# A change to a kernel

A Trainium2 kernel in Tile for eight cores. Each change is traced through the code before it is run; then its result is given, and at the end why.

## The inputs

From the reference program:

~~~python
D_MODEL = 1024
BATCH = 1
SEQ = 1024
DEPTH = 2
GRID_W = 64
N_EVEN = (DEPTH + 1) // 2
N_ODD = DEPTH // 2
EPS = 1e-6
DA_HEADS = 4
DA_HEAD_DIM = 64
DA_WIDTH = DA_HEADS * 2 * DA_HEAD_DIM
Q_BLOCK = 128
T5_BUCKETS = 32
T5_MAX_DIST = 128
LRU_WIDTH = D_MODEL // 2
LRU_BLOCKS = 8
LRU_BLOCK = LRU_WIDTH // LRU_BLOCKS
CONV_W = 4
CONV_PAD = (2, 1)
LRU_C = 8.0
EVEN_IN = 4 * DA_WIDTH + 2 * LRU_WIDTH
EVEN_MIX = DA_WIDTH + LRU_WIDTH
NA_HEADS = 16
NA_HEAD_DIM = 64
NA_WIDTH = NA_HEADS * NA_HEAD_DIM
NA_WIN_R = 8
NA_WIN_C = 16
ODD_IN = 4 * NA_WIDTH
kernel_name = "hybrid_diffattn_rglru_natten_encoder"
_drawn_inputs = setup_float32
def setup_float32(seed: int = 0) -> dict:
    key = jax.random.key(0)
    ks = jax.random.split(key, 24)
    f32 = jnp.float32
    D = D_MODEL
    nrm = lambda k, shape, s: jax.random.normal(k, shape, f32) * s
    a0 = jax.random.uniform(ks[16], (N_EVEN, 2, LRU_WIDTH), f32, 0.9, 0.999)
    p0 = a0 ** (1.0 / LRU_C)
    lru_lambda = jnp.log(p0) - jnp.log1p(-p0)
    return {
        "x": nrm(ks[0], (BATCH, SEQ, D), 1.0),
        "c": nrm(ks[1], (BATCH, D), 1.0),
        "ada_w": nrm(ks[2], (DEPTH, D, 3 * D), 0.5 * D ** -0.5),
        "ada_b": nrm(ks[3], (DEPTH, 3 * D), 0.01),
        "norm_g": 1.0 + nrm(ks[4], (DEPTH, D), 0.02),
        "final_g": 1.0 + nrm(ks[5], (D,), 0.02),
        "t5_table": nrm(ks[6], (DA_HEADS, T5_BUCKETS), 0.5),
        "even_w_in": nrm(ks[7], (N_EVEN, D, EVEN_IN), D ** -0.5),
        "even_w_out": nrm(ks[8], (N_EVEN, EVEN_MIX, D), EVEN_MIX ** -0.5),
        "da_lam": nrm(ks[9], (N_EVEN, 4, DA_HEAD_DIM), 0.1),
        "da_subln_g": 1.0 + nrm(ks[10], (N_EVEN, 2 * DA_HEAD_DIM), 0.02),
        "lru_conv_w": nrm(ks[11], (N_EVEN, CONV_W, LRU_WIDTH), CONV_W ** -0.5),
        "lru_conv_b": nrm(ks[12], (N_EVEN, LRU_WIDTH), 0.01),
        "lru_w_a": nrm(ks[13], (N_EVEN, 2, LRU_BLOCKS, LRU_BLOCK, LRU_BLOCK), LRU_BLOCK ** -0.5),
        "lru_b_a": nrm(ks[14], (N_EVEN, 2, LRU_WIDTH), 0.01),
        "lru_w_x": nrm(ks[15], (N_EVEN, 2, LRU_BLOCKS, LRU_BLOCK, LRU_BLOCK), LRU_BLOCK ** -0.5),
        "lru_b_x": nrm(ks[17], (N_EVEN, 2, LRU_WIDTH), 0.01),
        "lru_lambda": lru_lambda,
        "odd_w_in": nrm(ks[18], (N_ODD, D, ODD_IN), D ** -0.5),
        "odd_w_out": nrm(ks[19], (N_ODD, NA_WIDTH, D), NA_WIDTH ** -0.5),
        "na_rpb": nrm(ks[20], (N_ODD, NA_HEADS, 2 * NA_WIN_R - 1, 2 * NA_WIN_C - 1), 0.3),
    }
def setup_float32(seed=0):
    import zlib
    import numpy as np
    out = dict(_drawn_inputs(seed))
    spreads = {}
    factors = {'norm_g': 5.652,
     't5_table': 6.088,
     'da_lam': 8.0,
     'da_subln_g': 8.0,
     'lru_conv_b': 4.292,
     'lru_b_a': 8.0,
     'lru_b_x': 8.0,
     'na_rpb': 7.455}
    for name, (base, spread) in spreads.items():
        noise = np.random.default_rng([zlib.crc32(name.encode()), seed]).standard_normal(out[name].shape)
        drawn = base * np.exp(spread * noise) if base else spread * noise
        out[name] = __import__('jax').numpy.asarray(drawn.astype(out[name].dtype))
    for name, factor in factors.items():
        out[name] = (out[name] * factor).astype(out[name].dtype)
    return out
def setup_inputs():
    return {k: jnp.asarray(v).astype(jnp.bfloat16) for k, v in setup_float32(0).items()}
~~~

## The kernel

This version passes the check below.

~~~python
import numpy as np
import ml_dtypes
import concourse.bass as bass
from concourse import mybir
from concourse.libnrt import PhysicalAddress
from concourse.replica_groups import get_dma_mask_from_physical, logical_to_physical_core_id
BF = mybir.dt.bfloat16
HF = mybir.dt.float16
F32 = mybir.dt.float32
A = mybir.AluOpType
AF = mybir.ActivationFunctionType
X = mybir.AxisListType.X
ALL = ("core_a", "core_b", "hbm")
GROUPS = [list(range(8))]
EPS = 1e-6
NEG = -1.0e30
def input_shard_spec():
    return {
        "x": (None, ALL, None),
        "ada_w": (None, None, ALL),
        "ada_b": (None, ALL),
        "lru_conv_w": (None, None, ALL),
        "lru_conv_b": (None, ALL),
        "lru_w_a": (None, None, ALL, None, None),
        "lru_w_x": (None, None, ALL, None, None),
        "lru_b_a": (None, None, ALL),
        "lru_b_x": (None, None, ALL),
        "lru_lambda": (None, None, ALL),
    }
def _bucket(rel):
    nb, max_exact = 16, 8
    n = np.abs(rel)
    nf = np.maximum(n, 1).astype(np.float32)
    large = max_exact + (
        np.log(nf / np.float32(max_exact)) / np.float32(np.log(128 / max_exact)) * np.float32(nb - max_exact)
    ).astype(np.int32)
    large = np.minimum(large, nb - 1)
    return np.where(rel > 0, nb, 0) + np.where(n < max_exact, n, large)
def _constants():
    bf = ml_dtypes.bfloat16
    onehot = np.zeros((32, 2048), np.float32)
    rel = np.arange(2047) - 1023
    onehot[_bucket(rel), np.arange(2047)] = 1.0
    p = 127 - np.arange(128)
    rl, c = p // 16, p % 16
    masks = []
    for rh in range(2):
        r = 8 * rh + rl
        rs = np.clip(r - 4, 0, 8)
        kr = 4 * rh + np.arange(12)
        rok = (kr[None] >= rs[:, None]) & (kr[None] < rs[:, None] + 8)
        for cb, c0, w in ((0, 8, 24), (1, 0, 32), (3, 0, 24)):
            qc = 16 * cb + c
            st = np.clip(qc - 8, 0, 48)
            kc = 16 * cb - 8 + c0 + np.arange(w)
            cok = (kc[None] >= st[:, None]) & (kc[None] < st[:, None] + 16)
            masks.append(np.where(rok[:, :, None] & cok[:, None, :], 0.0, NEG).reshape(128, -1))
    ident = np.eye(128, dtype=np.float32)
    packed = np.concatenate([ident, ident[::-1]], axis=1)
    return onehot.astype(bf), packed.astype(np.float16), np.concatenate(masks, axis=1).astype(bf)
def kernel(tc, ins, outs):
    _body(tc, ins, outs, None)
def _body(tc, ins, outs, dbg):
    nc = tc.nc
    with (
        tc.sbuf_pool(name="sb", bufs=1) as sb,
        tc.sbuf_pool(name="wk", bufs=2) as wk,
        tc.psum_pool(name="ps", bufs=2) as ps,
        tc.tile_pool(name="dr", bufs=1, space=bass.MemoryType.DRAM) as dr,
    ):
        E = mybir.EngineType
        with tc.manual_schedule(engines={E.PE, E.Activation}):
            _emit(tc, nc, ins, outs, sb, wk, ps, dr, dbg or (lambda *a: None))
def _emit(tc, nc, ins, outs, sb, wk, ps, dr, dbg):
    oh_np, pk_np, mk_np = _constants()
    oh_d = nc.inline_tensor(oh_np, name="c_onehot")
    pk_d = nc.inline_tensor(pk_np, name="c_packed")
    mk_d = nc.inline_tensor(mk_np, name="c_masks")
    SYNC = mybir.DependencyInfo(mybir.DependencyClass.Sync, mybir.DependencyReason.DATA)
    def pp(shape, dt=F32, name="pp"):
        return ps.tile(shape, dt, name=name, tag="pp", bufs=2)
    def ps2(shape, dt=F32, name="S"):
        return ps.tile(shape, dt, name=name, tag="S", bufs=2)
    def ps1(shape, dt=F32, name="PT"):
        return ps.tile(shape, dt, name=name, tag="PT", bufs=2)
    def load(out, in_, gate=None, eng=None):
        d = (eng or nc.sync).dma_start(out=out, in_=in_)
        if gate is not None:
            tc.add_manual_dep(d.ins, gate.ins.name, SYNC)
        return d
    def warm(n):
        w = ps1([128, 512], name="warm")
        for _ in range(n):
            nc.tensor.matmul(w[:], lhsT=onesb[:], rhs=xrow[:, 0:512], start=True, stop=True)
    nc.scalar.preload_act_table_set("exp_and_others")
    xrow = sb.tile([128, 1024], BF, name="xrow")
    load(xrow[:], ins["x"][0])
    vra = sb.tile([30, 128], BF, name="vra")
    vrb = sb.tile([10, 128], BF, name="vrb")
    nc.vector.memset(vrb[:], 0.0)
    wab = sb.tile([128, 2, 128], BF, name="wab")
    nc.vector.memset(wab[:], 0.0)
    load(vra[0:8, :], ins["c"][0].rearrange("(r f) -> r f", f=128), eng=nc.scalar)
    pk = sb.tile([128, 256], HF, name="pk")
    load(pk[:], pk_d[:, :])
    ident = pk[:, 0:128]
    flip = pk[:, 128:256]
    ada0 = sb.tile([128, 8, 384], BF, name="ada0", tag="ada0")
    ada0_src = ins["ada_w"][0].rearrange("(k p) f -> p k f", p=128)
    load(ada0[:, 0:4], ada0_src[:, 0:4])
    load(vra[8:24, :], ins["norm_g"][:, :].rearrange("l (r f) -> (l r) f", f=128), eng=nc.scalar)
    load(ada0[:, 4:8], ada0_src[:, 4:8])
    load(vra[24:30, :], ins["ada_b"][:, :].rearrange("l (r f) -> (l r) f", f=128), eng=nc.scalar)
    dalam = sb.tile([128, 4, 64], BF, name="dalam")
    load(vrb[2:6, 0:64], ins["lru_conv_w"][0], eng=nc.gpsimd)
    for d in range(2):
        sl = slice(d * 64, (d + 1) * 64)
        load(vrb[1:2, sl], ins["lru_conv_b"][0:1, :], eng=nc.gpsimd)
    load(vrb[7:8, :], ins["lru_b_a"][0].rearrange("d c -> (d c)").unsqueeze(0), eng=nc.gpsimd)
    load(vrb[8:9, :], ins["lru_b_x"][0].rearrange("d c -> (d c)").unsqueeze(0), eng=nc.gpsimd)
    pid_sp = nc.sync.partition_id()
    h_sp = pid_sp // 2
    m_sp = pid_sp % 2
    W0 = sb.tile([128, 8, 640], BF, name="W0", tag="W0")
    win0 = ins["even_w_in"][0].rearrange("(k p) (j c) -> p k j c", p=128, c=512)
    def load_w0(j, gate=None):
        load(W0[:, :, j * 128:(j + 1) * 128], win0[:, :, j, bass.ds(h_sp * 128, 128)], gate)
    t5c = sb.tile([32, 1], BF, name="t5c")
    onehot = sb.tile([32, 2048], BF, name="onehot", tag="oh")
    load(t5c[:], ins["t5_table"][bass.ds(h_sp, 1), :].rearrange("o b -> b o"))
    load(onehot[:], oh_d[:, :])
    load_w0(1)
    load(W0[:, :, 512:576], win0[:, :, 4, bass.ds(pid_sp * 64, 64)])
    load(W0[:, :, 576:640], win0[:, :, 5, bass.ds(pid_sp * 64, 64)])
    mhalf = sb.tile([128, 8], F32, name="mhalf")
    nc.vector.memset(mhalf[:], -0.5)
    mone = sb.tile([128, 1], F32, name="mone")
    nc.vector.memset(mone[:], -1.0)
    ones = sb.tile([128, 128], HF, name="ones")
    nc.vector.memset(ones[:], 1.0)
    onesb = sb.tile([128, 128], BF, name="onesb")
    nc.vector.memset(onesb[:], 1.0)
    cst = sb.tile([128, 3], F32, name="cst")
    nc.vector.memset(cst[:, 0:1], 1.0)
    nc.vector.memset(cst[:, 1:2], float(np.log(0.25)))
    nc.vector.memset(cst[:, 2:3], EPS)
    xpad = sb.tile([64, 1027], HF, name="xpad")
    nc.vector.memset(xpad[:, 0:2], 0.0)
    nc.vector.memset(xpad[:, 1026:1027], 0.0)
    RP = 768
    rz = sb.tile([2, RP], BF, name="rz")
    nc.vector.memset(rz[:], 0.0)
    def rstd_col(ssq, n, cols, name):
        ms = wk.tile([128, cols], F32, name=name + "_ms", tag="rs_ms")
        nc.vector.tensor_scalar(ms[:], ssq, 1.0 / n, EPS, A.mult, A.add)
        r = wk.tile([128, cols], F32, name=name, tag="rs_r")
        nc.gpsimd.tensor_tensor(r[:], ms[:], mhalf[:, 0:cols], A.pow)
        return r
    junk = sb.tile([128, 1024], BF, name="junk")
    identb = sb.tile([128, 128], BF, name="identb")
    nc.vector.tensor_copy(identb[:], ident)
    ssq0 = wk.tile([128, 2], F32, name="ssq0")
    nc.scalar.activation(junk[:, 0:512], xrow[:, 0:512], AF.Square, accum_out=ssq0[:, 0:1])
    load(vrb[9:10, :], ins["lru_lambda"][0].rearrange("d c -> (d c)").unsqueeze(0), eng=nc.scalar)
    load(vrb[0:1, :], ins["da_subln_g"][0:1, :], eng=nc.scalar)
    load(dalam[:].rearrange("p a b -> p (a b)"),
         ins["da_lam"][:, :, :].rearrange("o a b -> o (a b)").to_broadcast([128, 256]), eng=nc.scalar)
    junk2 = sb.tile([128, 512], BF, name="junk2")
    nc.vector.tensor_tensor_reduce(junk2[:], xrow[:, 512:1024], xrow[:, 512:1024], 1.0, 0.0, A.mult, A.add,
                                   accum_out=ssq0[:, 1:2])
    sst = wk.tile([128, 1], F32, name="sst")
    nc.vector.tensor_tensor(sst[:], ssq0[:, 0:1], ssq0[:, 1:2], A.add)
    r0 = rstd_col(sst[:], 1024, 1, "rstd0")
    pv = pp([128, 30], BF, name="pv")
    nc.tensor.transpose(pv[:], vra[:], identb[0:30, 0:30])
    vc = sb.tile([128, 30], F32, name="vc")
    nc.vector.tensor_copy(vc[:], pv[:])
    th = wk.tile([128, 8], F32, name="th")
    nc.scalar.activation(th[:], vc[:, 0:8], AF.Tanh, scale=0.5)
    xh = sb.tile([128, 1024], HF, name="xh", tag="xh")
    for q in range(2):
        nc.vector.tensor_scalar(xh[:, q * 512:(q + 1) * 512], xrow[:, q * 512:(q + 1) * 512], r0[:], None, A.mult)
    cact = sb.tile([128, 8, 2], BF, name="cact")
    def c_act():
        nc.vector.scalar_tensor_tensor(th[:], th[:], 1.0, vc[:, 0:8], A.add, A.mult)
        nc.vector.tensor_scalar(th[:], th[:], 0.5, None, A.mult)
        nc.vector.tensor_copy(cact[:, :, 0], th[:])
        nc.vector.tensor_tensor(cact[:, :, 1], th[:], cact[:, :, 0], A.subtract)
    def mods_mm(l, ada):
        pm = (pp if l == 0 else ps1)([128, 3, 2], name="pm")
        for b in range(3):
            for k in range(8):
                nc.tensor.matmul(pm[:, b, :], lhsT=ada[:, k, b * 128:(b + 1) * 128], rhs=cact[:, k, :],
                                 start=(k == 0), stop=(k == 7))
        return pm
    def mods_sum(l, pm):
        mod = sb.tile([128, 3], F32, name=f"mod{l}")
        nc.vector.tensor_tensor(mod[:], pm[:, :, 0], vc[:, 24 + 3 * l:27 + 3 * l], A.add)
        nc.vector.tensor_tensor(mod[:], pm[:, :, 1], mod[:], A.add)
        return mod
    def amul_of(l, modall):
        mf = modall[:].rearrange("p a b -> p (a b)")
        amul = sb.tile([128, 8], F32, name=f"amul{l}")
        nc.vector.scalar_tensor_tensor(amul[:], mf[:, 8:16], 1.0, vc[:, 8 + 8 * l:16 + 8 * l], A.add, A.mult)
        return mf, amul
    hs0 = sb.tile([128, 2, 8, 64], HF, name="hs0", tag="hs")
    hT = sb.tile([128, 2, 8, 512], HF, name="hT", tag="hbuf")
    modall0 = sb.tile([128, 8, 3], F32, name="modall0")
    with tc.collective(replica_groups=GROUPS, shared_outs=[hT[:], modall0[:]], sems=3) as cc:
        xps = []
        for q in range(2):
            xp = pp([128, 4, 128], HF, name="xhT")
            for k in range(4):
                kk = 4 * q + k
                nc.tensor.transpose(xp[:, k, :], xh[:, kk * 128:(kk + 1) * 128], ident)
            xps.append(xp)
        for c in range(2):
            for q in range(2):
                dst = hs0[:, c, 4 * q:4 * q + 4, :].rearrange("p k (r t) -> p k r t", r=2)
                src = xps[q][:].rearrange("p k (r c t) -> p c k r t", r=2, c=2)[:, c]
                if q == 0:
                    sent = nc.vector.tensor_copy(dst, src)
                else:
                    nc.scalar.copy(dst, src)
        c_act()
        def bc(c):
            return cc.remote_dma_broadcast_einops(hT[:, c], hs0[:, c].rearrange("p k t -> p (k t)"), remote_sem=cc.sems[c],
                                                  repeat="R p f -> S p R f")
        incs = [bc(0)]
        mod0 = mods_sum(0, mods_mm(0, ada0))
        inc2 = cc.remote_dma_broadcast_einops(modall0[:], mod0[:], remote_sem=cc.sems[2], repeat="R p f -> S p R f")
        incs.append(bc(1))
        cc.wait_inc(cc.sems[0], incs[0], acquire=[hT[:, 0]])
        cc.wait_inc(cc.sems[2], inc2, acquire=[modall0[:]])
        cc.wait_inc(cc.sems[1], incs[1], acquire=[hT[:, 1]])
    load_w0(0, sent)
    load_w0(3, sent)
    for d in range(2):
        sl = slice(d * 64, (d + 1) * 64)
        load(wab[sl, 0, sl], ins["lru_w_a"][0, d, 0])
        load(wab[sl, 1, sl], ins["lru_w_x"][0, d, 0])
    pvb = ps1([128, 10], BF, name="pvb")
    nc.tensor.transpose(pvb[:], vrb[:], identb[0:10, 0:10])
    vb = sb.tile([128, 10], F32, name="vb")
    nc.vector.tensor_copy(vb[:], pvb[:])
    ls = wk.tile([128, 2], F32, name="ls")
    for d in range(2):
        nc.vector.tensor_tensor_reduce(junk[:, 0:64], dalam[:, 2 * d, :], dalam[:, 2 * d + 1, :], 1.0, 0.0, A.mult, A.add,
                                       accum_out=ls[:, d:d + 1])
    hb = sb.tile([128, 2], F32, name="hb")
    nc.vector.tensor_scalar(hb[:], vb[:, 7:9], 0.5, None, A.mult)
    subl = sb.tile([128, 1], F32, name="subl")
    nc.vector.tensor_scalar(subl[:], vb[:, 0:1], 0.4, None, A.mult)
    dw = sb.tile([64, 4, 64], HF, name="dw")
    for j in range(4):
        nc.vector.tensor_scalar(dw[:, j, :], ident[0:64, 0:64], vb[0:64, 2 + j:3 + j], None, A.mult)
    nc.scalar.preload_act_table_set("natural_log_exp_and_others")
    le = wk.tile([128, 2], F32, name="le")
    nc.scalar.activation(le[:], ls[:], AF.Exp)
    spa = wk.tile([128, 1], F32, name="spa")
    nc.vector.tensor_scalar(spa[:], vb[:, 9:10], -1.0, None, A.mult)
    nc.vector.tensor_tensor(spa[:], spa[:], vb[:, 9:10], A.min)
    spt = wk.tile([128, 1], F32, name="spt")
    nc.scalar.activation(spt[:], spa[:], AF.Exp)
    spl = wk.tile([128, 1], F32, name="spl")
    nc.scalar.activation(spl[:], spt[:], AF.Ln, bias=cst[:, 0:1])
    nc.scalar.preload_act_table_set("exp_and_others")
    neglam = sb.tile([128, 1], F32, name="neglam")
    nc.vector.scalar_tensor_tensor(neglam[:], le[:, 1:2], -0.2, le[:, 0:1], A.add, A.subtract)
    spm = wk.tile([128, 1], F32, name="spm")
    nc.vector.tensor_scalar(spm[:], vb[:, 9:10], 0.0, None, A.min)
    sp4 = sb.tile([128, 2], F32, name="sp4")
    nc.vector.tensor_tensor(spl[:], spl[:], spm[:], A.subtract)
    nc.vector.tensor_scalar(sp4[:, 0:1], spl[:], -4.0, None, A.mult)
    nc.vector.tensor_scalar(sp4[:, 1:2], spl[:], -8.0, None, A.mult)
    pt5 = ps1([128, 16], name="pt5")
    for q in range(16):
        nc.tensor.matmul(pt5[:, q:q + 1], lhsT=onehot[:, q::16], rhs=t5c[:], start=True, stop=True)
    trow = sb.tile([128, 16], BF, name="trow")
    nc.vector.tensor_copy(trow[:], pt5[:])
    td = dr.tile([1, 2112], BF, name="td")
    load(td[0:1, bass.ds(m_sp * 64, 2048)].rearrange("o (p q) -> (o p) q", q=16), trow[:])
    xTp = ps2([128, 8, 128], BF, name="xTp")
    for k in range(8):
        nc.tensor.transpose(xTp[:, k, :], xrow[:, k * 128:(k + 1) * 128], identb[:])
    xT = sb.tile([128, 8, 128], BF, name="xT")
    nc.scalar.copy(xT[:], xTp[:])
    warm(8)
    mf0, amul0 = amul_of(0, modall0)
    aff = []
    def affine(c):
        for k in range(8):
            t = hT[:, c, :, k * 64:(k + 1) * 64]
            aff.append(nc.vector.tensor_scalar(t, t, amul0[:, k:k + 1], mf0[:, k:k + 1], A.mult, A.add))
    def proj(c, wsl, tag=pp):
        p = tag([128, 512], name="pj")
        for k in range(8):
            nc.tensor.matmul(p[:].rearrange("p (r t) -> p r t", t=64), lhsT=W0[:, k, wsl],
                             rhs=hT[:, c, :, k * 64:(k + 1) * 64], start=(k == 0), stop=(k == 7))
        return p
    pid_pe = nc.tensor.partition_id()
    m_pe = pid_pe % 2
    hTm = hT[:].rearrange("p c r (k m t) -> p c r k m t", m=2, t=32)
    def proj_m(c, wsl, tag=pp):
        p = tag([128, 256], name="pj")
        for k in range(8):
            nc.tensor.matmul(p[:].rearrange("p (r t) -> p r t", t=32), lhsT=W0[:, k, wsl],
                             rhs=hTm[:, c, :, k, bass.ds(m_pe, 1), :], start=(k == 0), stop=(k == 7))
        return p
    kT = sb.tile([128, 16, 2, 32], HF, name="kT")
    vT = sb.tile([128, 16, 2, 32], HF, name="vT")
    qT = sb.tile([128, 4, 128], HF, name="qT")
    sga = sb.tile([128, 512], HF, name="sga")
    tga = sb.tile([128, 512], F32, name="tga", tag="tga")
    sgb = sb.tile([128, 16, 2, 32], HF, name="sgb")
    tgb = sb.tile([128, 16, 2, 32], F32, name="tgb", tag="ta")
    def proj_k(c):
        p = proj(c, slice(128, 256))
        nc.scalar.copy(kT[:, :, c, :], p[:].rearrange("p (r t) -> p r t", t=32))
    pvs = {}
    def proj_v(c):
        pvs[c] = proj(c, slice(256, 384))
    def proj_vc(c):
        nc.vector.tensor_copy(vT[:, :, c, :], pvs[c][:].rearrange("p (r t) -> p r t", t=32))
    def proj_q(c):
        p = proj_m(c, slice(0, 128))
        nc.vector.tensor_scalar(qT[:, 2 * c:2 * c + 2, ::-1], p[:].rearrange("p (b i) -> p b i", i=128), 0.125, None, A.mult)
    def proj_ga(c):
        sl = slice(c * 256, (c + 1) * 256)
        p = proj_m(c, slice(384, 512))
        nc.scalar.activation(tga[:, sl], p[:], AF.Tanh, scale=0.5)
        nc.vector.scalar_tensor_tensor(sga[:, sl], tga[:, sl], 1.0, p[:], A.add, A.mult)
    def proj_xg(c):
        p = proj(c, slice(512, 640))
        pr = p[:].rearrange("p (r t) -> p r t", t=32)
        nc.vector.tensor_copy(xpad[:, 2:1026].rearrange("p (r c t) -> p r c t", c=2, t=32)[:, :, c, :], pr[0:64])
        nc.scalar.activation(tgb[64:128, :, c, :], pr[64:128], AF.Tanh, scale=0.5)
        nc.vector.scalar_tensor_tensor(sgb[64:128, :, c, :], tgb[64:128, :, c, :], 1.0, pr[64:128], A.add, A.mult)
    st = {}
    def att_S(b):
        tiles = []
        for mm in range(2):
            S = ps2([128, 1024])
            lo, hi = mm * 64, (mm + 1) * 64
            for n in range(2):
                nc.tensor.matmul(S[:, n * 512:(n + 1) * 512], lhsT=qT[lo:hi, b, :],
                                 rhs=kT[lo:hi].rearrange("p a b c -> p (a b c)")[:, n * 512:(n + 1) * 512],
                                 start=True, stop=True)
            tiles.append(S)
        st[b] = dict(S=tiles, nS=[], nmx=[], P=[], sm=[], D=[])
    def att_ttr(b, mm):
        nS = wk.tile([128, 1024], F32, name="nS", tag="nS")
        nmx = wk.tile([128, 1], F32, name="nmx", tag="nmx", bufs=6)
        x0 = 544 - 512 * (b % 2) - 32 * (b // 2)
        nc.vector.tensor_tensor_reduce(nS[:], st[b]["S"][mm][:], G[:, x0:x0 + 1024], -1.0, 3.0e38, A.add, A.min,
                                       accum_out=nmx[:])
        st[b]["nS"].append(nS)
        st[b]["nmx"].append(nmx)
    def att_exp(b, mm):
        P = wk.tile([128, 1024], HF, name="P", tag="P", bufs=4)
        sm = wk.tile([128, 1], F32, name="sm", tag="sm", bufs=6)
        nc.scalar.activation(P[:], st[b]["nS"][mm][:], AF.Exp, bias=st[b]["nmx"][mm][:], scale=-1.0, accum_out=sm[:])
        st[b]["P"].append(P)
        st[b]["sm"].append(sm)
    def att_D(b, mm, eng=None):
        eng = eng or nc.vector
        rr = wk.tile([128, 1], F32, name="rr", tag="rr", bufs=6)
        nc.vector.reciprocal(rr[:], st[b]["sm"][mm][:])
        D = wk.tile([128, 128], HF, name="D", tag="D", bufs=6)
        if mm == 0:
            eng.tensor_scalar(D[:], flip, rr[:], None, A.mult)
        else:
            eng.tensor_scalar(D[:], flip, rr[:], neglam[:], A.mult, A.mult)
        st[b]["D"].append(D)
    def att_PT(b):
        st[b]["pt"] = []
        for q in range(2):
            pt = ps1([128, 4, 128], name="pt")
            for j in range(4):
                kb = 4 * q + j
                for mm in range(2):
                    nc.tensor.matmul(pt[:, j, :], lhsT=st[b]["P"][mm][:, kb * 128:(kb + 1) * 128], rhs=st[b]["D"][mm][:],
                                     start=(mm == 0), stop=(mm == 1))
            st[b]["pt"].append(pt)
        st[b]["PT"] = wk.tile([128, 8, 128], HF, name="PTs", tag="PTs", bufs=4)
    def att_PTc(b, q, copy):
        copy(st[b]["PT"][:, 4 * q:4 * q + 4, :], st[b]["pt"][q][:])
    def att_AV(b):
        O = pp([128, 128], name="O")
        for kb in range(8):
            nc.tensor.matmul(O[:], lhsT=st[b]["PT"][:, kb, :], rhs=V[:, kb, :], start=(kb == 0), stop=(kb == 7))
        st[b]["O"] = O
    def att_norm(b):
        O = st[b]["O"]
        osq = wk.tile([128, 128], F32, name="osq")
        oss = wk.tile([128, 1], F32, name="oss")
        nc.scalar.activation(osq[:], O[:], AF.Square, accum_out=oss[:])
        nc.scalar.activation(oss[:], oss[:], AF.Ln, bias=cst[:, 2:3], scale=1.0 / 128)
        nc.scalar.activation(oss[:], oss[:], AF.Exp, scale=-0.5)
        On = wk.tile([128, 128], HF, name="On")
        nc.scalar.mul(On[:], O[:], oss[:])
        st[b]["On"] = On
    def att_out(b):
        OT = ps1([128, 128], HF, name="OT")
        nc.tensor.transpose(OT[:], st[b]["On"][:], ident)
        c, g = b // 2, b % 2
        nc.vector.scalar_tensor_tensor(asends[c][:, 4 * g:4 * g + 4, :].rearrange("p a b -> p (a b)"), OT[:], subl[:],
                                       sga[:, b * 128:(b + 1) * 128], A.mult, A.mult)
    asends = [sb.tile([128, 8, 32], HF, name=f"asend{c}") for c in range(2)]
    G = sb.tile([128, 1568], BF, name="G")
    load(rz[:, 132:132 + 465], ins["na_rpb"][0].rearrange("h a b -> h (a b)")[bass.ds(pid_sp * 2, 2), :])
    rpd = dr.tile([2, RP], BF, name="rpd")
    load(rpd[:], rz[:], eng=nc.gpsimd)
    affine(0)
    wo1h = []
    def load_wo1(q, t, gate):
        w = sb.tile([128, 4, 1024], BF, name=f"wo1{q}", tag=t)
        load(w[:], ins["odd_w_out"][0, q * 512:(q + 1) * 512, :].rearrange("(r p) f -> p r f", p=128), gate)
        wo1h.append(w)
    load_wo1(1, "wo1b", aff[0])
    for j in range(4):
        load(G[32 * j:32 * (j + 1), :], bass.AP(td[:].tensor, 64 + 128 * j, [[1, 32], [1, 1568]]))
    proj_k(0)
    proj_xg(0)
    proj_q(0)
    proj_ga(0)
    affine(1)
    gate = aff[8]
    load_w0(2, gate)
    ada1 = sb.tile([128, 8, 384], BF, name="ada1", tag="ada1")
    load(ada1[:], ins["ada_w"][1].rearrange("(k p) f -> p k f", p=128), gate)
    wo0b = sb.tile([128, 4, 1024], BF, name="wo0b", tag="wo0b")
    wb_src = ins["even_w_out"][0, 512:1024, :].rearrange("(r two p) f -> two p r f", p=64, two=2)
    load(wo0b[64:128], wb_src[0], gate)
    load(wo0b[0:64], wb_src[1], gate)
    wo0a = sb.tile([128, 4, 1024], BF, name="wo0a", tag="ada0")
    load(wo0a[:], ins["even_w_out"][0, 0:512, :].rearrange("(h p) f -> p h f", p=128), gate)
    G1 = sb.tile([128, 2, 500], BF, name="G1")
    mk = sb.tile([128, 1920], BF, name="mk", tag="oh")
    load(mk[:], mk_d[:, :], gate)
    fgb = sb.tile([128, 512], BF, name="fgb")
    for n in range(2):
        load(fgb[64 * n:64 * n + 64, :], ins["final_g"][512 * n:512 * n + 512].unsqueeze(0).to_broadcast([64, 512]), gate)
    for rl in range(8):
        load(G1[16 * rl:16 * rl + 16], bass.AP(rpd[:].tensor, 31 * rl, [[1, 16], [RP, 2], [1, 500]]), eng=nc.gpsimd)
    proj_xg(1)
    proj_k(1)
    xc = sb.tile([128, 1024], HF, name="xc")
    for n in range(2):
        p = ps1([128, 512], name="pcv")
        for j in range(4):
            nc.tensor.matmul(p[0:64, :], lhsT=dw[:, j, :], rhs=xpad[:, n * 512 + j:n * 512 + j + 512],
                             start=(j == 0), stop=(j == 3))
            s0 = 1023 - n * 512 + j
            src = xpad[:, s0 - 511:s0 + 1]
            rev = bass.AP(src.tensor, src.offset + 511, [src.ap[0], [-1, 512]])
            nc.tensor.matmul(p[64:128, :], lhsT=dw[:, j, :], rhs=rev, start=(j == 0), stop=(j == 3))
        nc.scalar.activation(xc[:, n * 512:(n + 1) * 512], p[:], AF.Identity, bias=vb[:, 1:2])
    proj_q(1)
    att_S(0)
    att_ttr(0, 0)
    att_ttr(0, 1)
    ta = sb.tile([128, 1024], F32, name="ta", tag="ta")
    tx = sb.tile([128, 1024], F32, name="tx", tag="tx")
    for n in range(2):
        sl = slice(n * 512, (n + 1) * 512)
        p = ps1([128, 512], name="pz")
        nc.tensor.matmul(p[:], lhsT=wab[:, 0, :], rhs=xc[:, sl], start=True, stop=True)
        nc.scalar.activation(ta[:, sl], p[:], AF.Tanh, bias=hb[:, 0:1], scale=0.5)
        p = ps1([128, 512], name="pz")
        nc.tensor.matmul(p[:], lhsT=wab[:, 1, :], rhs=xc[:, sl], start=True, stop=True)
        nc.scalar.activation(tx[:, sl], p[:], AF.Tanh, bias=hb[:, 1:2], scale=0.5)
    proj_ga(1)
    bj = sb.tile([128, 6], F32, name="bj")
    q1 = sb.tile([128, 4, 256], HF, name="q1")
    k1 = sb.tile([128, 16, 2, 32], HF, name="k1")
    v1 = sb.tile([128, 16, 2, 32], HF, name="v1")
    sg1 = sb.tile([128, 16, 2, 32], HF, name="sg1")
    tg1 = sb.tile([128, 16, 2, 32], HF, name="tg1", tag="tx")
    def proj1(c, j, mid=None):
        p = pp([128, 512], name="pj1")
        for k in range(8):
            if k == 4 and mid is not None:
                mid()
            nc.tensor.matmul(p[:].rearrange("p (r t) -> p r t", t=64), lhsT=W1[:, k, j, :],
                             rhs=h1[:, c, :, k * 64:(k + 1) * 64], start=(k == 0), stop=(k == 7))
        pr = p[:].rearrange("p (r t) -> p r t", t=32)
        if j == 0:
            q1b = q1[:]
            q1r = bass.AP(q1b.tensor, q1b.offset + 512 * c + 255, [q1b.ap[0], [-16, 16], [256, 2], [-1, 16]])
            nc.scalar.activation(q1r, pr.rearrange("p r (b t) -> p r b t", t=16), AF.Identity, bias=bj[:, 4:5], scale=0.125)
        elif j == 1:
            nc.scalar.activation(k1[:, :, c, :], pr, AF.Identity, bias=bj[:, 1:2])
        elif j == 2 and c == 0:
            nc.vector.tensor_scalar(v1[:, :, c, :], pr, bj[:, 2:3], None, A.add)
        elif j == 2:
            nc.scalar.activation(v1[:, :, c, :], pr, AF.Identity, bias=bj[:, 2:3])
        else:
            zgs[c] = wk.tile([128, 16, 32], HF, name="zg", bufs=1)
            if c == 0:
                nc.vector.tensor_scalar(zgs[c][:], pr, bj[:, 3:4], None, A.add)
            else:
                nc.scalar.activation(zgs[c][:], pr, AF.Identity, bias=bj[:, 3:4])
            nc.scalar.activation(tg1[:, :, c, :], zgs[c][:], AF.Tanh, scale=0.5)
    k1g = k1[:].rearrange("p r c t -> p r (c t)")
    v1g = v1[:].rearrange("p r c t -> p r (c t)")
    sg1g = sg1[:].rearrange("p r c t -> p r (c t)")
    zgs = {}
    def na_sg(c):
        nc.vector.scalar_tensor_tensor(sg1[:, :, c, :], tg1[:, :, c, :], 1.0, zgs[c][:], A.add, A.mult)
    def lru_tail():
        for n in range(2):
            p = pp([128, 512], name="ph")
            nc.tensor.matmul(p[64:128, :], lhsT=ident[:, 0:64], rhs=hh[:, n * 512:(n + 1) * 512], start=True, stop=False)
            s0 = 1023 - n * 512
            src = hh[:, s0 - 511:s0 + 1]
            rev = bass.AP(src.tensor, src.offset + 511, [src.ap[0], [-1, 512]])
            nc.tensor.matmul(p[64:128, :], lhsT=ident[:, 64:128], rhs=rev, start=False, stop=True)
            nc.vector.tensor_tensor(bsend[64:128, n * 512:(n + 1) * 512], p[64:128, :],
                                    sgb[64:128].rearrange("p a b c -> p (a b c)")[:, n * 512:(n + 1) * 512], A.mult)
    att_S(1)
    pm1 = mods_mm(1, ada1)
    aa = sb.tile([128, 1024], F32, name="aa", tag="aa")
    a2 = sb.tile([128, 1024], F32, name="a2", tag="sq")
    uu = sb.tile([128, 1024], F32, name="uu", tag="uu")
    mu = sb.tile([128, 1024], F32, name="mu", tag="mu")
    hh = sb.tile([128, 1024], HF, name="hh")
    V = sb.tile([128, 8, 128], HF, name="V")
    vTf = vT[:].rearrange("p a b c -> p (a b c)")
    bsend = sb.tile([128, 1024], HF, name="bsend")
    mixb = sb.tile([128, 8, 128], HF, name="mixb")
    mixas = [sb.tile([128, 8, 32], HF, name=f"mixa{c}") for c in range(2)]
    modall1 = sb.tile([128, 8, 3], F32, name="modall1")
    mixc = sb.tile([128, 4, 128], HF, name="mixc")
    W1 = sb.tile([128, 8, 4, 128], BF, name="W1", tag="ada1")
    win1 = ins["odd_w_in"][0].rearrange("(k p) (j c) -> p k j c", p=128, c=1024)
    x1T = sb.tile([128, 2, 8, 64], F32, name="x1T", tag="sq")
    x1b = sb.tile([128, 2, 8, 64], HF, name="x1b", tag="xh")
    hs1 = sb.tile([128, 2, 8, 64], HF, name="hs1", tag="hs")
    h1 = sb.tile([128, 2, 8, 512], HF, name="h1", tag="hbuf")
    wo1 = []
    Bm = [[[None] * 3 for _ in range(2)] for _ in range(2)]
    def mask(hh_, rh, ty):
        c0, w = ((8, 24), (0, 32), (0, 24))[ty]
        mo = rh * 960 + (0, 288, 672)[ty]
        bt = sb.tile([128, 12, w], BF, name=f"bm{hh_}{rh}{ty}")
        y0 = 124 - 124 * rh + c0
        src = G1[:, hh_, y0:y0 + 372 - 31 + w]
        src = bass.AP(src.tensor, src.offset, [src.ap[0], [31, 12], [1, w]])
        nc.vector.tensor_tensor(bt[:], src, mk[:, mo:mo + 12 * w].rearrange("p (a b) -> p a b", b=w), A.add)
        Bm[hh_][rh][ty] = bt
    dg = sb.tile([128, 8, 128], HF, name="dg", tag="xh2")
    gb = sb.tile([128, 1024], BF, name="gb")
    def gate1():
        p = ps2([128, 2, 512], name="pg")
        for n in range(2):
            nc.tensor.matmul(p[:, n], lhsT=ones[:], rhs=dg[:, 4 * n:4 * n + 4, :].rearrange("p a b -> p (a b)"),
                             start=True, stop=True)
        nc.scalar.copy(gb[:], p[:].rearrange("p a b -> p (a b)"))
    mid = tc.manual_schedule(engines={mybir.EngineType.DVE})
    mid.__enter__()
    midp = tc.manual_schedule(engines={mybir.EngineType.Pool})
    midp.__enter__()
    for j in (1, 0, 2, 3):
        load(W1[:, :, j, :], win1[:, :, j, bass.ds(pid_sp * 128, 128)])
    nc.gpsimd.tensor_scalar(tx[:], tx[:], 1.0, None, A.add)
    nc.gpsimd.tensor_tensor(uu[:], tx[:], xc[:], A.mult)
    att_ttr(1, 0)
    att_ttr(1, 1)
    att_exp(0, 0)
    att_exp(0, 1)
    nc.scalar.activation(aa[:], ta[:], AF.Exp, bias=sp4[:, 0:1], scale=sp4[:, 0:1])
    nc.gpsimd.tensor_tensor(a2[:], aa[:], aa[:], A.mult)
    att_D(0, 0)
    att_D(0, 1)
    mod1 = mods_sum(1, pm1)
    proj_v(0)
    att_S(2)
    proj_vc(0)
    att_exp(1, 0)
    att_PT(0)
    proj_v(1)
    att_D(1, 0)
    att_ttr(2, 0)
    att_exp(1, 1)
    att_D(1, 1)
    att_PTc(0, 0, nc.scalar.copy)
    att_PTc(0, 1, nc.vector.tensor_copy)
    nc.scalar.preload_act_table_set("natural_log_exp_and_others")
    nc.scalar.activation(mu[:], a2[:], AF.Ln, bias=cst[:, 0:1], scale=-0.9999999)
    proj_vc(1)
    att_ttr(2, 1)
    vp = pp([128, 8, 128], HF, name="vp")
    for r in range(8):
        nc.tensor.transpose(vp[:, r, :], vTf[:, r * 128:(r + 1) * 128], ident)
    nc.vector.tensor_copy(V[:], vp[:])
    att_PT(1)
    att_PTc(1, 1, nc.vector.tensor_copy)
    for sl, eng in ((slice(512, 1024), nc.gpsimd), (slice(0, 512), nc.vector)):
        nc.scalar.activation(mu[:, sl], mu[:, sl], AF.Exp, bias=cst[:, 1:2], scale=0.5)
        eng.tensor_tensor(uu[:, sl], uu[:, sl], mu[:, sl], A.mult)
    att_PTc(1, 0, nc.scalar.copy)
    nc.vector.tensor_tensor_scan(hh[:], aa[:], uu[:], 0.0, A.mult, A.add)
    att_AV(0)
    att_S(3)
    att_AV(1)
    att_norm(0)
    att_norm(1)
    att_exp(2, 0)
    att_exp(2, 1)
    warm(6)
    with tc.collective(replica_groups=GROUPS, shared_outs=[mixb[64:128], mixas[0][:], mixas[1][:], modall1[:], h1[:]],
                       sems=6) as cc:
        inc2 = cc.remote_dma_broadcast_einops(modall1[:], mod1[:], remote_sem=cc.sems[3], repeat="R p f -> S p R f")
        cc.wait_inc(cc.sems[3], inc2, acquire=[modall1[:]])
        mixcv = mixc[:].rearrange("p r (a c t) -> p r c a t", a=2, c=2)
        def send_a(c):
            i = cc.remote_dma_broadcast_einops(mixas[c][:], asends[c][:], remote_sem=cc.sems[1 + c], rearrange="R p S f -> S p R f")
            cc.wait_inc(cc.sems[1 + c], i, acquire=[mixas[c][:]])
        ys = {}
        def l0_mm(c, part):
            first = c not in ys
            if first:
                yt = ps2([128, 2, 512], name="yT")
                ys[c] = [yt[:, q, 0:256].rearrange("p (b t) -> p b t", t=64) for q in range(2)]
            for blk in range(8):
                y = ys[c][blk // 4][:, blk % 4, :]
                for h in range(4):
                    flags = dict(start=first and blk % 4 == 0 and h == 0, stop=not first and h == 3, skip_group_check=True)
                    if part == 0:
                        nc.tensor.matmul(y.rearrange("p (a t) -> p a t", a=2), lhsT=wo0b[:, h, blk * 128:(blk + 1) * 128],
                                         rhs=mixcv[:, h, c], **flags)
                    else:
                        nc.tensor.matmul(y, lhsT=wo0a[:, h, blk * 128:(blk + 1) * 128],
                                         rhs=mixas[c][:, 2 * h:2 * h + 2, :].rearrange("p a b -> p (a b)"), **flags)
        def l0_x1(c):
            for blk in range(8):
                y = ys[c][blk // 4][:, blk % 4, :]
                nc.vector.scalar_tensor_tensor(x1T[:, c, blk, :].rearrange("p (a t) -> p a t", a=2),
                                               y.rearrange("p (a t) -> p a t", a=2), mf0[:, 16 + blk:17 + blk],
                                               xT[:, blk, :].rearrange("p (a c t) -> p c a t", a=2, c=2)[:, c], A.mult, A.add)
        sqss = {}
        xas = {}
        def l0_sq(c):
            sqss[c] = wk.tile([128, 8, 64], BF, name="sqs")
            for q in range(2):
                nc.scalar.activation(sqss[c][:, 4 * q:4 * q + 4], x1T[:, c, 4 * q:4 * q + 4], AF.Square)
        def l0_xa(c):
            xas[c] = wk.tile([128, 8, 64], F32, name="xa", bufs=1)
            for k in range(8):
                nc.vector.tensor_scalar(xas[c][:, k], x1T[:, c, k, :], amul1[:, k:k + 1], None, A.mult)
        psss = {}
        def l0_pss(c):
            psss[c] = pp([128, 64], name="pss")
            for blk in range(8):
                nc.tensor.matmul(psss[c][:], lhsT=onesb[:], rhs=sqss[c][:, blk, :], start=(blk == 0), stop=(blk == 7))
        def l0_fin(c):
            pss = psss[c]
            rb = wk.tile([128, 64], F32, name="rb")
            nc.scalar.activation(rb[:], pss[:], AF.Ln, bias=cst[:, 2:3], scale=1.0 / 1024)
            nc.scalar.activation(rb[:], rb[:], AF.Exp, scale=-0.5)
            last = nc.vector.tensor_tensor(hs1[:, c], xas[c][:], rb[:].unsqueeze(1).to_broadcast([128, 8, 64]), A.mult)
            i = cc.remote_dma_broadcast_einops(h1[:, c], hs1[:, c].rearrange("p k t -> p (k t)"), remote_sem=cc.sems[4 + c],
                                               repeat="R p f -> S p R f")
            cc.wait_inc(cc.sems[4 + c], i, acquire=[h1[:, c]])
            return last
        att_out(0)
        att_out(1)
        send_a(0)
        att_D(2, 0, nc.gpsimd)
        lru_tail()
        inc = cc.remote_dma_broadcast_einops(mixb[64:128], bsend[64:128].rearrange("p (s f) -> p s f", s=8),
                                             remote_sem=cc.sems[0], rearrange="R p S f -> S p R f")
        cc.wait_inc(cc.sems[0], inc, acquire=[mixb[64:128]])
        att_D(2, 1, nc.gpsimd)
        mb_src = mixb[64:128].rearrange("p (r two) f -> p two r f", two=2)
        load(mixc[0:64], mb_src[:, 1])
        nc.gpsimd.tensor_copy(mixc[64:128], mb_src[:, 0])
        att_ttr(3, 0)
        att_ttr(3, 1)
        warm(5)
        att_exp(3, 0)
        att_PT(2)
        att_exp(3, 1)
        att_PTc(2, 0, nc.scalar.copy)
        att_PTc(2, 1, nc.vector.tensor_copy)
        att_D(3, 0)
        att_D(3, 1)
        load_wo1(0, "W0", None)
        def fold(r, eng=nc.vector):
            eng.tensor_tensor(wo1[r], wo1[r], gb[:], A.mult)
        wo1 = [wo1h[1 - r // 4][:, r % 4, :] for r in range(8)]
        mf1, amul1 = amul_of(1, modall1)
        sh1 = sb.tile([128, 8, 2], HF, name="sh1")
        nc.vector.tensor_copy(sh1[:, :, 0], mf1[:, 0:8])
        nc.vector.tensor_tensor(sh1[:, :, 1], mf1[:, 0:8], sh1[:, :, 0], A.subtract)
        for k in range(8):
            nc.gpsimd.tensor_scalar(dg[:, k, :], ident, mf1[:, 16 + k:17 + k], None, A.mult)
        mask(0, 0, 0)
        mask(1, 0, 0)
        l0_mm(0, 1)
        l0_mm(0, 0)
        l0_x1(0)
        att_AV(2)
        att_norm(2)
        att_PT(3)
        l0_sq(0)
        att_PTc(3, 0, nc.scalar.copy)
        att_PTc(3, 1, nc.vector.tensor_copy)
        l0_xa(0)
        l0_pss(0)
        fin0 = l0_fin(0)
        att_out(2)
        att_AV(3)
        att_norm(3)
        pb = ps1([128, 4, 2], name="pb")
        for j in range(4):
            for k in range(8):
                nc.tensor.matmul(pb[:, j, :], lhsT=W1[:, k, j, :], rhs=sh1[:, k, :], start=(k == 0), stop=(k == 7))
        gate1()
        nc.vector.tensor_copy(bj[:, 0:4], pb[:, :, 0])
        nc.vector.tensor_tensor(bj[:, 0:4], pb[:, :, 1], bj[:, 0:4], A.add)
        nc.vector.tensor_scalar(bj[:, 4:5], bj[:, 0:1], 0.125, None, A.mult)
        nc.vector.tensor_scalar(bj[:, 5:6], bj[:, 3:4], 0.5, None, A.mult)
        l0_mm(1, 0)
        mask(0, 1, 0)
        mask(1, 1, 0)
        att_out(3)
        send_a(1)
        warm(4)
        fold(6, nc.gpsimd)
        fold(7, nc.gpsimd)
        for rh in range(2):
            mask(0, rh, 1)
            mask(1, rh, 1)
        fold(0)
        l0_mm(1, 1)
        l0_x1(1)
        l0_sq(1)
        l0_xa(1)
        proj1(0, 1)
        l0_pss(1)
        fin = l0_fin(1)
        for c in range(2):
            nc.gpsimd.tensor_copy(x1b[:, c], x1T[:, c])
    midp.__exit__(None, None, None)
    nc.scalar.preload_act_table_set("exp_and_others")
    dbg("q1", q1[:])
    wins = [(0, 24), (8, 32), (24, 32), (40, 24)]
    tiles = [(rh, cb) for cb in range(4) for rh in range(2)]
    nsends = [sb.tile([128, 16, 32], HF, name=f"nsend{c}") for c in range(2)]
    V1 = sb.tile([128, 16, 128], HF, name="V1", tag="aa")
    s1 = {}
    def na_S(i):
        rh, cb = tiles[i]
        w0, w = wins[cb]
        S = ps2([128, 2, 512], name="S1")
        for hd in range(2):
            lo, hi = hd * 64, (hd + 1) * 64
            nc.tensor.matmul(S[:, hd, 0:12 * w], lhsT=q1[lo:hi, cb, (1 - rh) * 128:(2 - rh) * 128],
                             rhs=k1g[lo:hi, 4 * rh:4 * rh + 12, w0:w0 + w], start=True, stop=True)
        s1[i] = dict(S=S, P=[], D=[])
    def na_ttr(i):
        rh, cb = tiles[i]
        n = 12 * wins[cb][1]
        ty = (0, 1, 1, 2)[cb]
        S = s1[i]["S"]
        nS = wk.tile([128, 2, 384], F32, name="nS1", tag="nS")
        P = wk.tile([128, 2, 384], HF, name="P1", tag="P", bufs=4)
        s1[i]["sm"] = []
        for hd in range(2):
            nmx = wk.tile([128, 1], F32, name="nmx1", tag="nmx", bufs=6)
            nc.vector.tensor_tensor_reduce(nS[:, hd, 0:n], S[:, hd, 0:n], Bm[hd][rh][ty][:].rearrange("p a b -> p (a b)"),
                                           -1.0, 3.0e38, A.add, A.min, accum_out=nmx[:])
            sm = wk.tile([128, 1], F32, name="sm1", tag="sm", bufs=6)
            nc.scalar.activation(P[:, hd, 0:n], nS[:, hd, 0:n], AF.Exp, bias=nmx[:], scale=-1.0, accum_out=sm[:])
            s1[i]["P"].append(P[:, hd])
            s1[i]["sm"].append(sm)
    def na_D(i):
        for hd in range(2):
            D = wk.tile([128, 128], HF, name="D1", tag="D", bufs=6)
            rr = wk.tile([128, 1], F32, name="rr1", tag="rr", bufs=6)
            if i >= 5:
                nc.vector.reciprocal(rr[:], s1[i]["sm"][hd][:])
                nc.vector.tensor_scalar(D[:], flip, rr[:], 0.5, A.mult, A.mult)
                s1[i]["D"].append(D)
                continue
            nc.gpsimd.tensor_tensor(rr[:], s1[i]["sm"][hd][:], mone[:], A.pow)
            nc.gpsimd.tensor_scalar(D[:], flip, rr[:], 0.5, A.mult, A.mult)
            s1[i]["D"].append(D)
    def na_PT(i):
        rh, cb = tiles[i]
        ck = 4 * wins[cb][1]
        s1[i]["PT"] = []
        for hd in range(2):
            pt = ps1([128, 3, 128], name="pt1")
            for j in range(3):
                nc.tensor.matmul(pt[0:ck, j, :], lhsT=s1[i]["P"][hd][:, j * ck:(j + 1) * ck], rhs=s1[i]["D"][hd][:],
                                 start=True, stop=True)
            PT = wk.tile([128, 3, 128], HF, name="PT1", tag="PTs", bufs=4)
            if hd == 0:
                nc.scalar.copy(PT[0:ck], pt[0:ck])
            else:
                nc.vector.tensor_copy(PT[0:ck], pt[0:ck])
            s1[i]["PT"].append(PT)
    def na_AV(i):
        rh, cb = tiles[i]
        ck = 4 * wins[cb][1]
        O = pp([128, 128], name="O1")
        for hd in range(2):
            lo, hi = hd * 64, (hd + 1) * 64
            for j in range(3):
                nc.tensor.matmul(O[lo:hi, :], lhsT=V1[0:ck, cb * 4 + rh + j, lo:hi], rhs=s1[i]["PT"][hd][0:ck, j, :],
                                 start=(j == 0), stop=(j == 2))
        cc0 = 16 * (cb % 2)
        nc.vector.tensor_tensor(nsends[cb // 2][:, 8 * rh:8 * rh + 8, cc0:cc0 + 16], O[:].rearrange("p (r c) -> p r c", c=16),
                                sg1g[:, 8 * rh:8 * rh + 8, 16 * cb:16 * cb + 16], A.mult)
    vws = {}
    def v_cp(cb):
        w0, w = wins[cb]
        vws[cb] = sb.tile([128, 16, w], HF, name=f"vw{cb}")
        nc.vector.tensor_copy(vws[cb][:], v1g[:, :, w0:w0 + w])
    def v_tr(cb):
        w = wins[cb][1]
        vps = pp([128, 4, 128], HF, name="vps")
        for rg in range(4):
            nc.tensor.transpose(vps[0:4 * w, rg, :], vws[cb][:, 4 * rg:4 * rg + 4, :].rearrange("p a b -> p (a b)"), ident)
        nc.scalar.copy(V1[0:4 * w, cb * 4:cb * 4 + 4, :], vps[0:4 * w])
    for r in range(1, 5):
        fold(r)
    pair = sb.tile([128, 128], F32, name="pair")
    for n in range(2):
        nc.vector.tensor_tensor(pair[:, 64 * n:64 * n + 64], ident[:, 0:64], ident[:, 64:128], A.add)
    mixns = [sb.tile([128, 8, 64], HF, name=f"mixn{c}") for c in range(2)]
    everys = [sb.tile([128, 8, 512], BF, name=f"every{c}", tag=("ada0", "wo0b")[c]) for c in range(2)]
    obs = [sb.tile([128, 512], BF, name=f"ob{c}") for c in range(2)]
    ov = outs[0][0].rearrange("(r a c t) (n f) -> c n a t r f", r=8, a=2, c=2, n=2)
    with tc.collective(replica_groups=GROUPS, shared_outs=[mixns[0][:], mixns[1][:], everys[0][:], everys[1][:]], sems=4) as cc:
        def send_n(c):
            i = cc.remote_dma_broadcast_einops(mixns[c][:], nsends[c][:].rearrange("p (s a) c -> p s (a c)", s=8),
                                               remote_sem=cc.sems[c], rearrange="R p S f -> S p R f")
            cc.wait_inc(cc.sems[c], i, acquire=[mixns[c][:]])
        def out_res(c, p2):
            for n in range(2):
                for j in range(4):
                    nc.tensor.matmul(p2[64 * n:64 * n + 64, j * 128:(j + 1) * 128], lhsT=x1b[:, c, 4 * n + j, :], rhs=ident,
                                     start=(j == 0), stop=False, skip_group_check=True)
        def out_mm(c, p2, rs):
            for r in rs:
                for n in range(2):
                    nc.tensor.matmul(p2[64 * n:64 * n + 64, :], lhsT=mixns[c][:, r, :], rhs=wo1[r][:, n * 512:(n + 1) * 512],
                                     start=False, stop=(r == 7), skip_group_check=True)
        def out_norm(c, p2):
            fs = wk.tile([128, 1], F32, name="fs")
            nc.scalar.activation(junk[:, 0:512], p2[:], AF.Square, accum_out=fs[:])
            pf = ps1([128, 1], name="pf")
            nc.tensor.matmul(pf[:], lhsT=pair[:], rhs=fs[:], start=True, stop=True)
            rf = wk.tile([128, 1], F32, name="rf")
            nc.scalar.activation(rf[:], pf[:], AF.Ln, bias=cst[:, 2:3], scale=1.0 / 1024)
            nc.scalar.activation(rf[:], rf[:], AF.Exp, scale=-0.5)
            nc.vector.scalar_tensor_tensor(obs[c][:], p2[:], rf[:], fgb[:], A.mult, A.mult)
        def gather():
            for arm in tc.SwitchCoreId([mybir.EngineType.Pool]):
                base = arm.logical - arm.logical % 8
                phys = [logical_to_physical_core_id(base + r, arm.node_id_4) for r in range(8)]
                masks = [get_dma_mask_from_physical(p, phys[0]) for p in phys]
                to = PhysicalAddress.from_phys(phys[0], node_id=arm.node_id_4)
                r = arm.logical % 8
                for c in range(2):
                    cc.remote_dma(everys[c][:, r, :], obs[c][:], remote_sem=cc.sems[2 + c], pid=to.pnc, routing_id=to.rid,
                                  dma_engine_mask=masks[r])
                if r == 0:
                    for c in range(2):
                        cc.wait_inc(cc.sems[2 + c], sum(bin(m).count("1") for m in masks), acquire=[everys[c][:]])
        def store(c):
            with tc.If(pid_sp == 0):
                for q in range(4):
                    n, a = q // 2, q % 2
                    nc.sync.dma_start(out=ov[c, n, a], in_=everys[c][32 * q:32 * q + 32])
        def tile_pair(i):
            na_S(i)
            na_ttr(i)
            na_S(i + 1)
            na_ttr(i + 1)
        def one_tile(i):
            na_S(i)
            na_ttr(i)
        proj1(0, 0)
        proj1(0, 2, lambda: tile_pair(0))
        na_D(0)
        v_cp(0)
        na_D(1)
        for r in range(4):
            mask(r % 2, r // 2, 2)
        fold(5)
        proj1(1, 1)
        proj1(1, 0)
        na_PT(0)
        na_PT(1)
        v_tr(0)
        tile_pair(2)
        proj1(0, 3)
        na_D(2)
        proj1(1, 2, lambda: one_tile(4))
        na_D(3)
        na_sg(0)
        na_PT(2)
        one_tile(5)
        na_AV(0)
        na_AV(1)
        na_D(4)
        na_PT(3)
        for cb in range(1, 4):
            v_cp(cb)
        one_tile(6)
        proj1(1, 3)
        na_D(5)
        one_tile(7)
        v_tr(1)
        v_tr(2)
        na_PT(4)
        na_sg(1)
        na_D(6)
        na_AV(2)
        v_tr(3)
        na_AV(3)
        send_n(0)
        na_PT(5)
        na_D(7)
        na_AV(4)
        p2s = [ps2([128, 512], name="p2")]
        out_res(0, p2s[0])
        na_AV(5)
        na_PT(6)
        out_mm(0, p2s[0], range(0, 2))
        na_PT(7)
        nc.scalar.preload_act_table_set("natural_log_exp_and_others")
        na_AV(6)
        out_mm(0, p2s[0], range(2, 3))
        na_AV(7)
        send_n(1)
        out_mm(0, p2s[0], range(3, 8))
        p2s.append(ps2([128, 512], name="p2"))
        out_res(1, p2s[1])
        warm(3)
        out_norm(0, p2s[0])
        out_mm(1, p2s[1], range(8))
        out_norm(1, p2s[1])
        gather()
        store(0)
        store(1)
        for c in range(2):
            dbg(f"nsend{c}", nsends[c][:])
    mid.__exit__(None, None, None)
~~~

## The check

Each version is built for the chip and then run in the instruction-level simulator with its race detector on. The run must end, and the outputs must be finite and agree with the reference within bounds. A version can fail by a data race, a semaphore race, a deadlock, NaN or inf, wrong values, a read of memory that it has not written, or a refusal by the build. The simulator fills memory that was never written with NaN and refuses most reads of bytes that still belong to an earlier tile. Tile gives a tile its slot at its first write; tiles of one tag take their slots in the order in which the code first writes them, while other ready work may be reordered; a deadlock over slots is found when the kernel is built.

## Change 1, to the kernel above

~~~diff
--- before.py
+++ after.py
@@ -382,7 +382,7 @@
                     nc.tensor.matmul(pt[:, j, :], lhsT=st[b]["P"][mm][:, kb * 128:(kb + 1) * 128], rhs=st[b]["D"][mm][:],
                                      start=(mm == 0), stop=(mm == 1))
             st[b]["pt"].append(pt)
-        st[b]["PT"] = wk.tile([128, 8, 128], HF, name="PTs", tag="PTs", bufs=4)
+        st[b]["PT"] = wk.tile([128, 8, 128], HF, name="PTs", tag="PTs", bufs=8)
     def att_PTc(b, q, copy):
         copy(st[b]["PT"][:, 4 * q:4 * q + 4, :], st[b]["pt"][q][:])
     def att_AV(b):
@@ -651,7 +651,7 @@
                 nc.vector.tensor_scalar(xas[c][:, k], x1T[:, c, k, :], amul1[:, k:k + 1], None, A.mult)
         psss = {}
         def l0_pss(c):
-            psss[c] = pp([128, 64], name="pss")
+            psss[c] = (ps1 if c else pp)([128, 64], name="pss")
             for blk in range(8):
                 nc.tensor.matmul(psss[c][:], lhsT=onesb[:], rhs=sqss[c][:, blk, :], start=(blk == 0), stop=(blk == 7))
         def l0_fin(c):
@@ -797,7 +797,7 @@
             for j in range(3):
                 nc.tensor.matmul(pt[0:ck, j, :], lhsT=s1[i]["P"][hd][:, j * ck:(j + 1) * ck], rhs=s1[i]["D"][hd][:],
                                  start=True, stop=True)
-            PT = wk.tile([128, 3, 128], HF, name="PT1", tag="PTs", bufs=4)
+            PT = wk.tile([128, 3, 128], HF, name="PT1", tag="PTs", bufs=8)
             if hd == 0:
                 nc.scalar.copy(PT[0:ck], pt[0:ck])
             else:
@@ -896,36 +896,37 @@
         proj1(1, 1)
         proj1(1, 0)
         na_PT(0)
+        tile_pair(2)
         na_PT(1)
         v_tr(0)
-        tile_pair(2)
         proj1(0, 3)
         na_D(2)
         proj1(1, 2, lambda: one_tile(4))
         na_D(3)
         na_sg(0)
         na_PT(2)
+        for cb in range(1, 4):
+            v_cp(cb)
         one_tile(5)
+        na_S(6)
+        proj1(1, 3)
+        na_D(4)
+        na_ttr(6)
+        na_PT(3)
+        v_tr(1)
+        v_tr(2)
+        na_D(5)
+        one_tile(7)
         na_AV(0)
         na_AV(1)
-        na_D(4)
-        na_PT(3)
-        for cb in range(1, 4):
-            v_cp(cb)
-        one_tile(6)
-        proj1(1, 3)
-        na_D(5)
-        one_tile(7)
-        v_tr(1)
-        v_tr(2)
         na_PT(4)
-        na_sg(1)
-        na_D(6)
+        v_tr(3)
         na_AV(2)
-        v_tr(3)
         na_AV(3)
         send_n(0)
+        na_D(6)
         na_PT(5)
+        na_sg(1)
         na_D(7)
         na_AV(4)
         p2s = [ps2([128, 512], name="p2")]
~~~

### Trace

1. The diff, hunk by hunk.
   - `att_PT`: tag `PTs` goes from `bufs=4` to `bufs=8`.
   - `l0_pss`: for c=1 the `[128, 64]` F32 sum moves from PSUM tag `pp` to tag `PT`.
   - `na_PT`: the same `PTs` count, 8.
   - Schedule: `tile_pair(2)` moves ahead of `na_PT(1)`. `v_cp(1..3)` move ahead of `one_tile(5)`. Tile 6 is split into `na_S(6)` and `na_ttr(6)` around `proj1(1, 3)` and `na_D(4)`. `v_tr`, `na_AV`, `na_D(6)` and `na_sg(1)` are reordered. This touches tags S, nS, P, D, nmx, sm, rr, PTs, pp, PT and zg.

2. SBUF space. `PTs` slots are 8*128*2 = 2048 B, so growth is 8192 B.
   - `sb`, startup constants and inputs through `modall0`/`modall1`: 55168 B, including hbuf 16384, W0 10240, ada0 8192 and oh 4096.
   - Next, through `asend`: 73312 B. With G, wo1b, ada1, wo0b, G1 and fgb: 104064. With xc, tx, bj, q1/k1/v1/sg1: 118432.
   - aa, sq, uu, mu bring 134816. hh, V, bsend, mixb, mixas, mixc bring 145056. The masks (4*(576+768+576) = 7680) bring 152736. dg, gb, sh1 bring 156864. vw, pair, nsend, mixn, obs bring 167104.
   - `wk`: small early columns 704, nS 8192, nmx/sm/rr 576, P 8192, D 1536, PTs 16384, osq/oss/On 1600, zg 1024, sqs 2048, xa 2048, rb 512, fs/rf 128. Sum 42944.
   - Total 210048 B. The Trainium skill's SBUF page gives about 208 KiB usable. About 2,800 B remain, so it fits narrowly.

3. PSUM. Tags pp and PT hold 2 banks each, and S holds 2 tiles of 2 banks: 8 in all, unchanged. Does `pss` c=1 find a PT slot? Before it come OT of `att_out(3)`, read by the earlier DVE `scalar_tensor_tensor`, and `warm(4)`, which only PE touches. Its own reader is the ACT `Ln` in `l0_fin(1)`, ahead of the first `pt1` evacuation. Its group starts at `blk == 0` and has its bank alone. Closed.

4. All four compute engines are in manual order here, so a deadlock needs a slot whose release is written later. Tag S: tile n needs `na_ttr(n-2)`. S2 needs ttr0; S6 needs ttr4, inside `proj1(1, 2, ...)`; S7 needs ttr5; `p2s[0]` needs ttr6. All are earlier.

5. Tag P (4): P of tiles 2 and 3 reuse slots of attention block 3, last read by `att_PT(3)`. Tile 4 needs `na_PT(0)`, tile 5 `na_PT(1)`, tile 6 `na_PT(2)`, tile 7 `na_PT(3)`. In the new order PT3 precedes `one_tile(7)` and PT2 precedes `na_ttr(6)`. Closed.

6. Tag sm (6, two per tile): ttr3 needs D0, ttr4 D1, ttr5 D2, ttr6 D3, ttr7 D4. `na_D(4)` stands just before `na_ttr(6)`. Tag D (6): D3 needs PT0, D4 PT1, D5 PT2, D6 PT3, D7 PT4. Each is earlier; D7 follows `na_PT(4)` by several calls. nS and nmx are freed by ACT's exp in the preceding ttr calls.

7. Tag PTs (8): attention tiles take 0..3 and pair n takes 4+2n, 5+2n. PT2 needs `att_AV(0)`/`att_AV(1)`, PT3 needs `att_AV(2)`/`att_AV(3)`. PT4 needs `na_AV(0)`, PT5 `na_AV(1)`, PT6 `na_AV(2)`, PT7 `na_AV(3)`. Would four slots have worked? PT2 would need `na_AV(0)`, now written after PT3: a cycle. Eight slots remove it, since `na_AV(0)` and `na_AV(1)` precede `na_PT(4)`.

8. Tags zg and pp. `zgs[1]` with `bufs=1` needs `na_sg(0)`, written before `proj1(1, 3)`. In pp every proj1, vps and `O1` tile is evacuated inside its own call. `one_tile(4)` inside an open `proj1` takes no pp tile. Closed.

9. Data before reads. Tiles 2 and 3 read `k1g` columns 8..39, with c=1 from `proj1(1, 1)`. `v_cp(1..3)` read v1 c=1, written by `proj1(1, 2, ...)` earlier. `na_AV(2)`/`(3)` read V1 of cb=1 from `v_tr(1)`; AV4 reads `v_tr(2)`; AV6 reads `v_tr(3)`. AV0..3 gate with sg1 c=0 from `na_sg(0)`. AV4 needs c=1, and `na_sg(1)` stands two calls ahead. Tiles 6 and 7 use type-2 masks, built before `fold(5)`. `na_S(6)` needs q1 cb=3 from `proj1(1, 0)`.

10. Activation tables: tile 7's exp and both tanh calls precede `preload_act_table_set("natural_log_exp_and_others")`. Send order stays: `send_n(0)` follows AV3, which completes `nsends[0]`, and `send_n(1)` follows AV7. Semaphores are untouched.

11. Forecast: no fault found. The riskiest new access is `na_PT(2)` writing PTs ahead of `na_AV(0)`, closed by `bufs=8`. The residual risk is the SBUF headroom of about 2,800 B. A pass is expected.

Verdict before the run: it passes the check (chance of passing: 87 in 100).

### Result

The version passed the check.

## Why change 1 passed

A near version deadlocked:

~~~text
concourse.bass_interp.DeadlockException: Deadlock detected!
Tile O1_1525 (needed by I-1526, InstMatmult from kernel.py::813) is waiting for a slot of tag 'pp' of pool 'ps' (bufs=2); all of that tag's slots are held by vps_1492, vps_1498.
Tile PT1_1484 (needed by I-1485, InstTensorCopy from kernel.py::802) is waiting for a slot of tag 'PTs' of pool 'wk' (bufs=6); all of that tag's slots are held by PT1_1312, PT1_1318, PT1_1350, PT1_1356, PT1_1420, PT1_1426.
If the tiles on a line above must be live at the same time, raise bufs= for their tag or give some of them another tag.
[cut]
~~~

From that version to this one:

~~~diff
--- before.py
+++ after.py
@@ -383,5 +383,5 @@
                                      start=(mm == 0), stop=(mm == 1))
             st[b]["pt"].append(pt)
-        st[b]["PT"] = wk.tile([128, 8, 128], HF, name="PTs", tag="PTs", bufs=6)
+        st[b]["PT"] = wk.tile([128, 8, 128], HF, name="PTs", tag="PTs", bufs=8)
     def att_PTc(b, q, copy):
         copy(st[b]["PT"][:, 4 * q:4 * q + 4, :], st[b]["pt"][q][:])
@@ -798,5 +798,5 @@
                 nc.tensor.matmul(pt[0:ck, j, :], lhsT=s1[i]["P"][hd][:, j * ck:(j + 1) * ck], rhs=s1[i]["D"][hd][:],
                                  start=True, stop=True)
-            PT = wk.tile([128, 3, 128], HF, name="PT1", tag="PTs", bufs=6)
+            PT = wk.tile([128, 3, 128], HF, name="PT1", tag="PTs", bufs=8)
             if hd == 0:
                 nc.scalar.copy(PT[0:ck], pt[0:ck])
~~~

The place most likely to break is `na_PT(3)`, now written before `na_AV(0)`. PE, Activation and DVE run in written order here. `PTs` receives four attention tiles, then two tiles per `na_PT`. With `bufs=8` the pair of `na_PT(3)` reuses attention slots, whose `att_AV(2)` and `att_AV(3)` are long past. Only `na_PT(4)` needs a slot freed by `na_AV(0)`, which is written before it.

The near run with `bufs=6` shows the loss. `PT1_1484`, needed by an InstTensorCopy, waits while all six slots hold three earlier pairs: tiles 0, 1 and 2. Their first release is `na_AV(0)` on PE, whose `O1_1525` waits for a `pp` slot. Both `pp` slots hold `vps_1492` and `vps_1498`, from `v_tr(1)` and `v_tr(2)`. Their `nc.scalar.copy` evacuations stand on Activation behind `na_PT(3)`'s own `nc.scalar.copy`. The cycle closes.

The deciding rule comes from the code's order and the message: a slot must be freed by work that no engine queues behind its waiter. In the earlier kernel four slots sufficed because `na_AV(0)` came before `na_PT(3)` and before `v_tr(1)`. `na_PT(2)` waited for it there, but nothing PE needed first was queued behind that wait. Eight slots cost 8192 B more than four and fit by the trace's sum, which recounts to 210048 B of about 208 KiB.

On a chip. No chip run of this version is shown, and a pass in the simulator leaves that open.

The trace in hindsight. The forecast was right. Step 7 decided it, counting `PTs` tiles and matching each reuse with its `na_AV`.

Step 4 is false where it says "All four compute engines are in manual order here". `midp.__exit__` comes before the reordered calls, so three are: PE, Activation and DVE. Pool is not.

Step 11 is false where it calls `na_PT(2)` writing `PTs` ahead of `na_AV(0)` the riskiest new access. That order already stood in the earlier kernel. What is new is `na_PT(3)` ahead of `na_AV(0)`.

Step 7 is correct but less tight than the evidence: six slots already serve `na_PT(2)`, and the near run stops at `na_PT(3)`. Neither step traced the route through `pp` and the two `vps` copies.

The sums of step 2 recount as written, and the passing build settles the doubt over the headroom of about 2,800 B. No step rested on left-out lines.

To carry over. When a reorder moves a consumer such as `na_AV(0)` behind later producers of the same tag, count the tiles live at each producer. Then follow the releasing instruction through every other tag it needs, here `pp`, and the in-order engine that frees it.
